# A change to a kernel

A Trainium2 kernel in raw Bass. Each change is traced through the code before it is run; then its result is given, and at the end why.

## The inputs

From the reference program:

~~~python
D_MODEL = 1024
BATCH = 1
SEQ = 512
DEPTH = 1
CHUNK = 64
CONV_CH = D_MODEL
CONV_WIDTH = 31
SG_WIDTH = D_MODEL
SG_HEADS = 8
SG_HEAD_DIM = SG_WIDTH // SG_HEADS
SG_BLOCK = 128
N_GROUPS = 4
EXPERTS_PER_GROUP = 8
N_EXPERTS = N_GROUPS * EXPERTS_PER_GROUP
TOP_K = 2
D_EXPERT = D_MODEL // 2
EXPERT_BLOCK = 256
IN_COLS = 2 * CONV_CH + 2 * SG_WIDTH + 2 * D_MODEL
EPS = 1e-6
N_HEADS_A = 8
HEAD_DIM_A = 64
N_IDX_HEADS = 16
IDX_DIM = 64
TOPK_MAX = 256
N_HEADS_B = 8
QK_NOPE_DIM = 64
QK_ROPE_DIM = 32
V_DIM_B = 64
Q_LORA = 384
KV_LORA = 256
D_MIX = N_HEADS_A * HEAD_DIM_A + N_HEADS_B * V_DIM_B
D_FF = 2816
ROPE_THETA = 10000.0
Q_BLOCK = 128
PROJ_SIZES = (
    N_HEADS_A * HEAD_DIM_A,
    HEAD_DIM_A,
    HEAD_DIM_A,
    N_IDX_HEADS * IDX_DIM,
    IDX_DIM,
    N_IDX_HEADS,
    Q_LORA,
    KV_LORA,
    QK_ROPE_DIM,
)
D_PROJ = sum(PROJ_SIZES)
_drawn_inputs = setup_inputs
def setup_inputs(seed=0):
    out = dict(first_inputs(seed))
    for name, value in second_inputs(seed + 1).items():
        if name != "x":
            out[name + "_2"] = value
    return out
def setup_inputs(seed=0):
    import zlib
    import numpy as np
    out = dict(_drawn_inputs(seed))
    spreads = {}
    factors = {'conv_ln_g': 2.897,
     'sg_ln_g': 3.708,
     'sg_ln_b': 3.307,
     'b_sg': 4.55,
     'b_router_group': 3.818,
     'b_router_expert': 4.312,
     'g_q_lat_2': 5.801,
     'g_kv_lat_2': 3.269,
     'g_ffn2_2': 3.158}
    for name, (base, spread) in spreads.items():
        noise = np.random.default_rng([zlib.crc32(name.encode()), seed]).standard_normal(out[name].shape)
        drawn = base * np.exp(spread * noise) if base else spread * noise
        out[name] = __import__('jax').numpy.asarray(drawn.astype(out[name].dtype))
    for name, factor in factors.items():
        out[name] = (out[name] * factor).astype(out[name].dtype)
    return out
~~~

## The kernel

This version passes the check below. Parts that the changes do not touch are left out, as marked.

~~~python
from contextlib import ExitStack
import numpy as np
import concourse.bass as bass
from concourse import mybir
P = 128
T = 512
TT = T // P
D = 1024
KT = D // P
EPS = 1e-6
CONV_W = 31
PAD = CONV_W - 1
# ... lines 13 to 54 left out
K_ID, K_ONE, K_UP, K_RA, K_RB = 0, 128, 256, 384, 512
# ... lines 56 to 91 left out
def program(nc, A, out):
    with ExitStack() as ctx:
# ... lines 94 to 106 left out
        sq_ = sb("sq", 2 * T)
        vec = sb("vec", 432)
        def tiles(t, n=T):
            return t[:, :].rearrange("p (k n) -> p k n", n=n)
        xT, sq = tiles(xT_), tiles(sq_)
        raw = raw_[:, :].rearrange("p (s k n) -> p s k n", s=RAW, k=CK)
        whi = whi_[:, :].rearrange("p (s k n) -> p s k n", s=SPLIT, k=CK)
        wlo = wlo_[:, :].rearrange("p (s k n) -> p s k n", s=SPLIT, k=CK)
        ident, ones = const[:, K_ID:K_ID + P], const[:, K_ONE:K_ONE + P]
        at = {}
        n_vec = 0
        for name, n in (("b_in", 48), ("conv_b", 8), ("conv_ln_g", 8), ("conv_ln_b", 8), ("b_conv_out", 8),
                        ("sg_ln_g", 8), ("sg_ln_b", 8), ("b_sg_out", 8), ("b_out", 8), ("norm_mix_g", 8),
                        ("norm_ffn_g", 8), ("norm_final_g", 8), ("g_ffn1_2", 8), ("g_mix_2", 8), ("g_ffn2_2", 8),
                        ("g_final_2", 8), ("g_q_lat_2", 3), ("g_kv_lat_2", 2)):
            at[name] = (n_vec, n)
            n_vec += n
        n_conv = n_vec
        n_vec += 8 * CONV_W
        assert n_vec <= 424
        conv_w = vec[:, n_conv:n_conv + 8 * CONV_W].rearrange("p (c j) -> p c j", j=CONV_W)
        def gain_of(name):
            o, n = at[name]
            return vec[:, o:o + n]
        def col(name, k):
            o, n = at[name]
            return vec[:, o + k:o + k + 1]
        both_gains = vec[:, 424:432]
        NR = GROUPS + EXPERTS
        wr_ = sb("w_router", KT * NR + NR)
        wr = wr_[:, 0:KT * NR].rearrange("p (k e) -> p k e", e=NR)
        br = wr_[:, KT * NR:KT * NR + NR]
        gather_row = sb("gather_row", PASSES + 2, I32)
        scatter_row = sb("scatter_row", PASSES + 2, I32)
        row_weight = sb("row_weight", PASSES + 2)
        S_PAIR, S_ODD, S_END = 0, PASSES, 2 * PASSES
        sched = sb("schedule", 2 * PASSES + EXPERTS, I32)
        g_cur = [sb(f"gather_now{b}", 1, I32) for b in range(2)]
        s_cur = [sb(f"scatter_now{b}", 1, I32) for b in range(2)]
        pos_i = sb("slot_of_token", TT * TOP, I32)
        e_int = sb("expert_of_pass", 2 * PASSES, I32)
        AR = 25600
        with ExitStack() as c1:
            hhi_ = c1.enter_context(nc.sbuf_tensor("h_hi", [P, KT * T], F32R))
            hlo_ = c1.enter_context(nc.sbuf_tensor("h_lo", [P, KT * T], F32R))
            with nc.sbuf_tensor("arena1", [P, AR], F32) as ar1:
                pass
            with ExitStack() as c2:
                ahi_ = c2.enter_context(nc.sbuf_tensor("act_hi", [P, FT * T], F32R))
                alo_ = c2.enter_context(nc.sbuf_tensor("act_lo", [P, FT * T], F32R))
                gated_ = c2.enter_context(nc.sbuf_tensor("gated", [P, 4 * T], F32))
            with nc.sbuf_tensor("arena3", [P, AR], F32) as ar3:
                pass
        with nc.sbuf_tensor("expert_input", [P, 2 * KT * T], F32) as hx_:
            pass
        hhi, hlo = tiles(hhi_), tiles(hlo_)
        ahi, alo = tiles(ahi_), tiles(alo_)
        gated = gated_[:, :].rearrange("p (s k n) -> p s k n", s=2, k=2)
        sig = tiles(ar1[:, 0:4096])
        conv = sig
        APW = PAD + T
        a_pad = ar1[:, 4096:4096 + KT * APW].rearrange("p (k n) -> p k n", n=APW)
        vtok = ar1[:, 4096:8192].rearrange("p (t d) -> p t d", d=D)
        v = tiles(ar1[:, 8448:12544])
        hF = v
        u = tiles(ar1[:, 12544:16640])
        wsg_in = ar1[:, 12544:12544 + 1024].rearrange("p (h k) -> p h k", k=P)
        ga = tiles(ar1[:, 16640:20736])
        x_tok = ar1[:, 16640:20736].rearrange("p (t d) -> p t d", d=D)
        vec_rows = ar1[:, 0:256].rearrange("p (r f) -> p r f", f=P)
        tap_rows = ar1[:, 256:1280]
        x_tok2 = ar1[:, 8448:12544].rearrange("p (t d) -> p t d", d=D)
        gb = xT
        wsgT = ar1[:, 20736:21760].rearrange("p (h q) -> p h q", q=P)
        bsg = ar1[:, 21760:22784].rearrange("p (h q) -> p h q", q=P)
        stat_mean2 = ar1[:, 23808:24320]
        conv_tmp = tiles(ar1[:, 24320:25344])
        v_squares, conv_squares = conv_tmp[:, 0, :], conv_tmp[:, 1, :]
        sg_tmp = tiles(ar1[:, 22784:23808])
        wgu = [ar1[:, o:o + 8192].rearrange("p (k w n) -> p k w n", k=KT, w=2) for o in (0, 12288)]
        wd = [ar1[:, o:o + 4096].rearrange("p (k n) -> p k n", k=4) for o in (8192, 20480)]
        h2 = tiles(hx_[:, 0:4096])
        h_tok = hx_[:, 4096:8192].rearrange("p (t d) -> p t d", d=D)
        xg = [ar1[:, 24576 + b * 512:24576 + b * 512 + 512] for b in range(2)]
        y_tok = ar1[:, 0:8192].rearrange("p (t j d) -> p t j d", t=TT, j=TOP)
        y_sum = ar1[:, 8192:12288].rearrange("p (t d) -> p t d", d=D)
        xgT = [raw_[:, b * 512:b * 512 + 512].rearrange("p (c m) -> p c m", m=P) for b in range(2)]
        h_sg = [raw_[:, 1024 + b * 256:1280 + b * 256] for b in range(2)]
        heT = [raw_[:, 1536 + b * 256:1792 + b * 256].rearrange("p (c m) -> p c m", m=P) for b in range(2)]
        y_row = [raw_[:, 2048 + b * 512:2560 + b * 512] for b in range(2)]
        psum = ctx.enter_context(nc.psum_tensor("psum", [P, 8, T], F32))
        def bank(g, m):
            return psum[:, 4 * (g % 2) + m, :]
        consts_in = sem("consts_in")
        tables_in = sem("tables_in")
        vec_in = sem("vector_rows_in")
        vec_t = sem("vectors_transposed")
        vec_r = sem("vectors_ready")
        w_raw = [sem(f"w_raw{i}") for i in range(RAW)]
        w_raw2 = [sem(f"w_raw_up{i}") for i in range(RAW)]
        w_hi = sem("w_hi_ready")
        w_lo = sem("w_lo_ready")
        w_used = sem("w_used")
        evac = [sem("psum_group_read0"), sem("psum_group_read1")]
        x_in = sem("x_in")
        sg_in = sem("w_sg_in")
        x_t = sem("x_transposed")
        x_r = sem("x_ready")
        wsg_t = sem("w_sg_transposed")
        wsg_r = sem("w_sg_ready")
        pad_r = sem("conv_pad_ready")
        eps_r = sem("eps_ready")
        sq_r = sem("square_ready")
        sq_u = sem("square_summed")
        tot_r = sem("squares_total")
        gain_r = sem("gains_ready")
        std_r = sem("root_ready")
        h_r = sem("normed_ready")
        hi_r = sem("act_hi_ready")
        lo_r = sem("act_lo_ready")
        dchain = sem("dve_step")
        conv_s = sem("conv_step")
        conv_p = sem("conv_step_of_gpsimd")
        conv_m = sem("conv_product_of_gpsimd")
        mm_r = sem("mean_summed")
        mean_r = sem("mean_ready")
        cen_r = sem("centred_ready")
        nrm_r = sem("layer_normed")
        vn_r = sem("v_ready")
        v_t = sem("v_transposed")
        vt_r = sem("v_on_tokens")
        sv_r = sem("spatial_sum_ready")
        s_r = sem("gate_product_ready")
        c_r = sem("conv_act_ready")
        m_r = sem("mix_ready")
        def group_read(eng, g):
            if g >= 0:
                eng.wait_ge(evac[g % 2], g // 2 + 1)
        chain = {"d": 0}
        def dlink(eng, ins):
            chain["d"] += 1
            ins.then_inc(dchain, 1)
            eng.wait_ge(dchain, chain["d"])
        cnt = dict.fromkeys(("sq_act", "sq_pe", "root", "inverse", "hi_act", "hi_dve", "h_dve", "x_dve"), 0)
        def square(eng, src, gain=1.0):
            if cnt["sq_act"] >= 2:
                eng.wait_ge(sq_u, cnt["sq_act"] - 1)
            eng.activation(sq[:, cnt["sq_act"] % 2, :], src, ACT.Square, scale=gain).then_inc(sq_r, 1)
            cnt["sq_act"] += 1
        def squares(eng, src, tile_wait, n=KT, gain=None):
            for k in range(n):
                tile_wait(k)
                square(eng, src[:, k, :], 1.0 if gain is None else gain[:, k:k + 1])
        def sum_squares(eng, b, n=KT):
            for k in range(n):
                eng.wait_ge(sq_r, cnt["sq_pe"] + 1)
                eng.matmul(psum[:, b, :], ones, sq[:, cnt["sq_pe"] % 2, :], start=(k == 0),
                           stop=(k == n - 1)).then_inc(sq_u, 1)
                cnt["sq_pe"] += 1
        def root(eng, b, width=D):
            eng.wait_ge(sq_u, cnt["sq_act"])
            eng.activation(stat_std[:, :], psum[:, b, :], ACT.Sqrt, bias=eps_col, scale=1.0 / width).then_inc(std_r, 1)
        def inverse(eng):
            cnt["inverse"] += 1
            eng.wait_ge(std_r, cnt["inverse"])
            dlink(eng, eng.reciprocal(stat_std[:, :], stat_std[:, :]))
# ... lines 273 to 280 left out
        def low_parts(eng, src, ks=range(KT)):
            for k in ks:
                cnt["hi_dve"] += 1
                eng.wait_ge(hi_r, cnt["hi_dve"])
# ... lines 285 to 289 left out
        def gained_low(eng, gain, ks):
            for k in ks:
                cnt["hi_dve"] += 1
                eng.wait_ge(hi_r, cnt["hi_dve"])
                eng.scalar_tensor_tensor(out=hlo[:, k, :], in0=xT[:, k, :], scalar=gain[:, k:k + 1],
                                         in1=hhi[:, k, :].bitcast(F32), op0=ALU.mult, op1=ALU.subtract).then_inc(lo_r, 1)
        def add_squares(eng, base, acc):
            eng.wait_ge(sq_r, base + 2)
            eng.tensor_tensor(acc, sq[:, 0, :], sq[:, 1, :], ALU.add).then_inc(sq_u, 2)
            for k in range(2, KT):
                eng.wait_ge(sq_r, base + k + 1)
                eng.wait_ge(sq_u, base + k)
                eng.tensor_tensor(acc, acc, sq[:, (base + k) % 2, :], ALU.add).then_inc(sq_u, 1)
        def total_squares(eng, acc, b):
            cnt["sq_pe"] += KT
            eng.wait_ge(sq_u, cnt["sq_pe"])
            eng.matmul(psum[:, b, :], ones, acc, start=True, stop=True).then_inc(tot_r, 1)
        def root_of_total(eng, dst, b):
            cnt["root"] += 1
            eng.wait_ge(tot_r, cnt["root"])
            eng.activation(dst, psum[:, b, :], ACT.Sqrt, bias=eps_col, scale=1.0 / D).then_inc(std_r, 1)
# ... lines 311 to 397 left out
        def pool_block1(pool):
# ... lines 399 to 414 left out
            add_squares(pool, KT, v_squares)
            pool.wait_ge(sq_u, 2 * KT)
            add_squares(pool, 2 * KT, conv_squares)
# ... lines 418 to 431 left out
        def pe_block1(pe):
# ... lines 433 to 455 left out
            for k in range(KT):
                mm = pe.matmul(psum[:, 0, :], ones, v[:, k, :], start=(k == 0), stop=(k == KT - 1))
# ... lines 458 to 461 left out
            total_squares(pe, v_squares, 0)
            pe.wait_ge(std_r, 2)
# ... lines 464 to 468 left out
            for k in range(KT):
                mm = pe.matmul(psum[:, 1, :], ones, conv[:, k, :], start=(k == 0), stop=(k == KT - 1))
# ... lines 471 to 488 left out
            pe.wait_ge(std_r, 3)
# ... lines 490 to 504 left out
        def act_block1(act):
# ... lines 506 to 519 left out
            root(act, 0)
# ... lines 521 to 715 left out
        h_dram = nc.dram_tensor("normed_rows", (2 * T, HALF), F32, kind="Internal").ap()
        y_dram = nc.dram_tensor("expert_rows", (2 * TOP * T, HALF), F32, kind="Internal").ap()
        SC = [0]
        def scratch(*dims):
            n = int(np.prod(dims))
            o = SC[0]
            SC[0] += n
            assert SC[0] <= 2560
            t = raw_[:, o:o + n]
            if len(dims) == 2:
                t = t.rearrange("p (a b) -> p a b", b=dims[1])
            if len(dims) == 3:
                t = t.rearrange("p (a b c) -> p a b c", b=dims[1], c=dims[2])
            return t
        lg = scratch(TT, NR)
        g_max, g_sel, g_w, v1, v2, i1, i2, den = (scratch(TT, 1) for _ in range(8))
        token_scale = scratch(TT, 1)
        g_tmp, g_hot = scratch(TT, GROUPS), scratch(TT, GROUPS)
        e_all = scratch(TT, GROUPS, PER_GROUP)
        es, e_tmp, e_hot = scratch(TT, PER_GROUP), scratch(TT, PER_GROUP), scratch(TT, PER_GROUP)
        ex = scratch(TT, GROUPS + 1)
        hot = [scratch(TT, EXPERTS) for _ in range(TOP)]
        hots, place = scratch(TT, EXPERTS), scratch(TT, EXPERTS)
        w_tok = [scratch(TT, 1) for _ in range(TOP)]
        pos_f = scratch(TT, TOP)
        n_pass, p_end, p_base = scratch(EXPERTS), scratch(EXPERTS), scratch(EXPERTS)
        NA, NPS = TT * TOP, PASSES + 2
        slot_f, pass_f, choice = scratch(TT, TOP), scratch(TT, TOP), scratch(TT, TOP)
        held = scratch(NA, 2, NPS)
        slot_hot = sq_[:, :].rearrange("p (a s) -> p a s", s=P)
        pass_hot = stat_mean[:, 0:NA * NPS].rearrange("p (a n) -> p a n", n=NPS)
        over = scratch(EXPERTS, T // CAP)
        e_of = scratch(PASSES)
        late = raw_[:, 2560:2560 + PASSES * EXPERTS].rearrange("p (n e) -> p n e", e=EXPERTS)
        pos = pos_i[:, :].rearrange("p (t j) -> p t j", j=TOP)
        def iota(n):
            return const[:, K_IOTA:K_IOTA + n]
        def load_expert(sp, e, b):
            def rows(name, k):
                src = A[name].rearrange("o e (k p) n -> (o e) p k n", p=P)
                return src[e] if isinstance(e, int) else src[bass.ds(e, 1)].rearrange("o p k n -> p (o k) n")
            sp.dma_start(wgu[b][:, :, 0, :], rows("w_expert_gate", KT)).then_inc(w_gu[b], 16)
            sp.dma_start(wgu[b][:, :, 1, :], rows("w_expert_up", KT)).then_inc(w_gu[b], 16)
            sp.dma_start(wd[b], rows("w_expert_down", 4)).then_inc(w_dn[b], 16)
        def sp_router(sp):
            wv = A["w_router_group"].rearrange("o (k p) e -> p (o k) e", p=P)
            we = A["w_router_expert"].rearrange("o (k p) e -> p (o k) e", p=P)
            with nc.allow_non_contiguous_dma(reason="router weights"):
                sp.dma_start(wr[:, :, 0:GROUPS], wv).then_inc(wr_in, 16)
                sp.dma_start(wr[:, :, GROUPS:NR], we).then_inc(wr_in, 16)
                sp.dma_start(br[:, 0:GROUPS], A["b_router_group"].to_broadcast([P, GROUPS])).then_inc(wr_in, 16)
                sp.dma_start(br[:, GROUPS:NR], A["b_router_expert"].to_broadcast([P, EXPERTS])).then_inc(wr_in, 16)
        def sp_moe(sp):
            sp.wait_ge(w_used, C_WO + 1)
            load_expert(sp, 0, 0)
            sp.wait_ge(lo_r, 4 * KT)
            load_expert(sp, 1, 1)
            for t in range(TT):
                sp.wait_ge(moe["h_tok"], t + 1)
                sp.dma_start(h_dram[2 * P * t:2 * P * (t + 1), :].rearrange("(p h) d -> p (h d)", h=2),
                             h_tok[:, t, :]).then_inc(moe["h_dram"], 16)
            sp.wait_ge(moe["h_dram"], 16 * TT)
            sp.wait_ge(moe["tables"], 1)
            with sp.Fori(1, EXPERTS // 2) as i:
                for b in range(2):
                    end = sp.value_load(sched[0:1, bass.ds(S_END + 2 * i - 2 + b, 1)], min_val=0, max_val=PASSES)
                    sp.wait_ge(moe["pass"], end + 1)
                    load_expert(sp, 2 * i + b, b)
            sp.wait_ge(moe["done"], 1)
            for t in range(TT):
                sp.dma_start(y_tok[:, t, :, :].rearrange("p j d -> p (j d)"),
                             y_dram[2 * TOP * P * t:2 * TOP * P * (t + 1), :].rearrange(
                                 "(p r) d -> p (r d)", r=2 * TOP)).then_inc(y_in[t], 16)
        def pe_moe(pe):
            pe.wait_ge(wr_in, 64)
            group_read(pe, G_WO)
            for k in range(KT):
                pe.wait_ge(h_r, KT + k + 1)
                for t in range(TT):
                    mm = pe.matmul(psum[:, 1, t * 64:t * 64 + NR], h2[:, k, t * P:(t + 1) * P], wr[:, k, :],
# ... lines 796 to 807 stand in the diff
                    pe.wait_ge(moe["h_tok"], 1)
                for k in range(KT):
                    mm = pe.transpose(psum[:, 2 + 2 * (t % 3) + k // 4, (k % 4) * P:(k % 4 + 1) * P],
                                      h2[:, k, t * P:(t + 1) * P], ident)
                mm.then_inc(moe["x_t"], 1)
            pe.wait_ge(moe["onehot"], 1)
            for t in range(TT):
                for q in range(t):
                    pe.matmul(psum[:, 1, t * 32:t * 32 + 32], ones, hots[:, q, :], start=(q == 0), stop=False)
                pe.matmul(psum[:, 1, t * 32:t * 32 + 32], const[:, K_UP:K_UP + P], hots[:, t, :], start=(t == 0),
                          stop=True)
            for t in range(TT):
                mm = pe.matmul(psum[:, 1, P:P + 32], ones, hots[:, t, :], start=(t == 0), stop=(t == TT - 1))
            mm.then_inc(moe["rank"], 1)
            pe.wait_ge(moe["pos"], 1)
            for a in range(NA):
                mm = pe.matmul(psum[:, 1, 256:256 + 2 * NPS], slot_hot[:, a, :], held[:, a, :, :].rearrange(
                    "p f n -> p (f n)"), start=(a == 0), stop=(a == NA - 1))
            mm.then_inc(moe["table"], 1)
            def turn(n, b):
                pe.wait_ge(gathered[b], 16 * (n // 2 + 1) if isinstance(n, int) else n * 8 + (16 - 8 * b))
                if not isinstance(n, int) or n >= 2:
                    pe.wait_ge(moe["x"], n - 1)
                for c in range(4):
                    mm = pe.transpose(psum[:, b, c * P:(c + 1) * P], xg[b][:, c * P:(c + 1) * P], ident)
                mm.then_inc(moe["x_t"], 1)
            def gate_up(n, b, w):
                for k in range(KT):
                    for q in range(2):
                        mm = pe.matmul(psum[q * CAP:(q + 1) * CAP, 2 + b, :].rearrange("p (w n) -> p w n", w=2),
                                       xgT[b][:, k % 4, (k // 4) * CAP:(k // 4 + 1) * CAP],
                                       wgu[w][:, k, :, q * 256:(q + 1) * 256], start=(k == 0), stop=(k == KT - 1))
                mm.then_inc(moe["gu"], 1)
            def down(n, b, w):
                for k in range(4):
                    for q in range(2):
                        mm = pe.matmul(psum[q * CAP:(q + 1) * CAP, 6 + b, :],
                                       heT[b][:, k % 2, (k // 2) * CAP:(k // 2 + 1) * CAP],
                                       wd[w][:, k, q * T:(q + 1) * T], start=(k == 0), stop=(k == 3))
                mm.then_inc(moe["pass"], 1)
            def pass_(n, b):
                pair = pe.value_load(sched[0:1, n:n + 1] if isinstance(n, int) else sched[0:1, bass.ds(S_PAIR + n, 1)],
                                     min_val=0, max_val=EXPERTS // 2 - 1)
                odd = pe.value_load(sched[0:1, S_ODD + n:S_ODD + n + 1] if isinstance(n, int)
                                    else sched[0:1, bass.ds(S_ODD + n, 1)], min_val=0, max_val=1)
                pe.wait_ge(moe["x"], n + 1)
                if not isinstance(n, int) or n >= 2:
                    pe.wait_ge(moe["y"], n - 1)
                with pe.If(odd < 1):
                    pe.wait_ge(w_gu[0], pair * 32 + 32)
                    gate_up(n, b, 0)
                with pe.Else():
                    pe.wait_ge(w_gu[1], pair * 32 + 32)
                    gate_up(n, b, 1)
                if b == 0:
                    turn(n + 1, 1)
                pe.wait_ge(moe["prod"], n + 1)
                for c in range(2):
                    mm = pe.transpose(psum[:, 4 + b, c * P:(c + 1) * P], h_sg[b][:, c * P:(c + 1) * P], ident)
                mm.then_inc(moe["h_t"], 1)
                pe.wait_ge(moe["h"], n + 1)
                with pe.If(odd < 1):
                    pe.wait_ge(w_dn[0], pair * 16 + 16)
                    down(n, b, 0)
                with pe.Else():
                    pe.wait_ge(w_dn[1], pair * 16 + 16)
                    down(n, b, 1)
            def two(i):
                turn(2 * i, 0)
                for b in range(2):
                    pass_(2 * i + b, b)
            pe.wait_ge(moe["tables"], 1)
            pe.sem_inc(moe["pass"], 1)
            two(0)
            total = pe.value_load(sched[0:1, S_END + EXPERTS - 1:S_END + EXPERTS], min_val=1, max_val=PASSES)
            with pe.Fori(1, PASSES // 2) as i:
                with pe.If(i * 2 < total):
                    two(i)
            for t in range(TT):
                pe.wait_ge(moe["sums"], t + 1)
                for k in range(KT):
                    mm = pe.transpose(psum[:, k, t * P:(t + 1) * P], y_sum[:, t, k * P:(k + 1) * P], ident)
                    if t == TT - 1:
# ... lines 891 to 897 stand in the diff
                act.wait_ge(moe["x_t"], t + 1)
                act.activation(h_tok[:, t, :], psum[:, 2 + 2 * (t % 3):4 + 2 * (t % 3), :].rearrange(
                    "p b n -> p (b n)"), ACT.Identity, scale=token_scale[:, t, :]).then_inc(moe["h_tok"], 1)
            act.wait_ge(moe["exp_in"], 2)
            act.activation(ex, ex, ACT.Exp).then_inc(moe["exp"], 1)
            def pass_(n, b):
                act.wait_ge(moe["x_t"], n + 1 + TT)
                act.activation(xgT[b], psum[:, b, :].rearrange("p (c m) -> p c m", m=P), ACT.Copy).then_inc(
                    moe["x"], 1)
            def pass2(n, b):
                act.wait_ge(moe["gu"], n + 1)
                if not isinstance(n, int) or n >= 2:
                    act.wait_ge(moe["h_t"], n - 1)
                act.activation(h_sg[b], psum[:, 2 + b, 0:256], ACT.Silu).then_inc(moe["act"], 1)
            def two(i):
                pass_(2 * i, 0)
                pass2(2 * i, 0)
                pass_(2 * i + 1, 1)
                pass2(2 * i + 1, 1)
            act.wait_ge(moe["tables"], 1)
            two(0)
            total = act.value_load(sched[0:1, S_END + EXPERTS - 1:S_END + EXPERTS], min_val=1, max_val=PASSES)
            with act.Fori(1, PASSES // 2) as i:
                with act.If(i * 2 < total):
                    two(i)
        def dve_moe(dve):
            dve.wait_ge(tables_in, 16)
            dve.tensor_tensor(both_gains, gain_of("norm_final_g"), gain_of("g_ffn1_2"), ALU.mult).then_inc(gain_r, 1)
            for k in range(KT):
                group_read(dve, G_WO + k // 4)
                dve.tensor_scalar(h2[:, k, :], xT[:, k, :], col("norm_ffn_g", k), None, ALU.mult).then_inc(h_r, 1)
            cnt["inverse"] += 1
            dve.wait_ge(std_r, cnt["inverse"])
            dve.reciprocal(token_scale.rearrange("p t o -> p (t o)"), over[:, 0, 0:TT]).then_inc(moe["scale"], 1)
            dve.wait_ge(moe["logits"], 1)
            dve.wait_ge(wr_in, 64)
            def bc(t, n):
                return t.to_broadcast([P, TT, n])
            def row(n):
                return iota(n).unsqueeze(1).to_broadcast([P, TT, n])
            def link(ins):
                dlink(dve, ins)
            def first_max(vals, n, best, where, one_hot, tmp):
                link(dve.tensor_reduce(best, vals, AX.X, ALU.max))
                link(dve.tensor_tensor(tmp, vals, bc(best, n), ALU.is_equal))
                link(dve.tensor_scalar(tmp, tmp, -99.0, 99.0, ALU.mult, ALU.add))
                link(dve.tensor_tensor(tmp, tmp, row(n), ALU.add))
                link(dve.tensor_reduce(where, tmp, AX.X, ALU.min))
                link(dve.tensor_tensor(one_hot, row(n), bc(where, n), ALU.is_equal))
            lg_ps = psum[:, 1, 0:TT * 64].rearrange("p (t e) -> p t e", e=64)[:, :, 0:NR]
            dve.wait_ge(moe["scale"], 1)
            link(dve.tensor_tensor(lg, lg_ps, bc(token_scale, NR), ALU.mult))
            link(dve.tensor_tensor(lg, lg, br.unsqueeze(1).to_broadcast([P, TT, NR]), ALU.add))
            gl = lg[:, :, 0:GROUPS]
            first_max(gl, GROUPS, g_max, g_sel, g_hot, g_tmp)
            dve.tensor_tensor(ex[:, :, 0:GROUPS], gl, bc(g_max, GROUPS), ALU.subtract).then_inc(moe["exp_in"], 1)
            link(dve.tensor_tensor(e_all, lg[:, :, GROUPS:NR].rearrange("p t (g j) -> p t g j", g=GROUPS),
                                   g_hot.unsqueeze(3).to_broadcast([P, TT, GROUPS, PER_GROUP]), ALU.mult))
            link(dve.tensor_reduce(es, e_all.rearrange("p t g j -> p t j g"), AX.X, ALU.add))
            first_max(es, PER_GROUP, v1, i1, e_hot, e_tmp)
            link(dve.scalar_tensor_tensor(out=es, in0=e_hot, scalar=FAR, in1=es, op0=ALU.mult, op1=ALU.add))
            first_max(es, PER_GROUP, v2, i2, e_hot, e_tmp)
            dve.tensor_tensor(ex[:, :, GROUPS:GROUPS + 1], v2, v1, ALU.subtract).then_inc(moe["exp_in"], 1)
            for j, i_ in enumerate((i1, i2)):
                link(dve.scalar_tensor_tensor(out=i_, in0=g_sel, scalar=float(PER_GROUP), in1=i_, op0=ALU.mult,
                                              op1=ALU.add))
                link(dve.tensor_tensor(hot[j], row(EXPERTS), bc(i_, EXPERTS), ALU.is_equal))
            dve.tensor_tensor(hots, hot[0], hot[1], ALU.add).then_inc(moe["onehot"], 1)
            dve.wait_ge(moe["exp"], 1)
            link(dve.tensor_reduce(g_w, ex[:, :, 0:GROUPS], AX.X, ALU.add))
            link(dve.tensor_scalar(den, ex[:, :, GROUPS:GROUPS + 1], 1.0, None, ALU.add))
            link(dve.tensor_tensor(den, den, g_w, ALU.mult))
            link(dve.reciprocal(w_tok[0], den))
            link(dve.tensor_tensor(w_tok[1], w_tok[0], ex[:, :, GROUPS:GROUPS + 1], ALU.mult))
            dve.wait_ge(moe["rank"], 1)
            link(dve.tensor_scalar(over, iota(T // CAP).unsqueeze(1).to_broadcast([P, EXPERTS, T // CAP]), float(CAP), None,
                                   ALU.mult))
            link(dve.tensor_tensor(over, psum[:, 1, P:P + EXPERTS].unsqueeze(2).to_broadcast([P, EXPERTS, T // CAP]),
                                   over, ALU.is_gt))
            link(dve.tensor_reduce(n_pass, over, AX.X, ALU.add))
            link(dve.tensor_tensor_scan(p_end, ones[:, 0:EXPERTS], n_pass, 0.0, ALU.mult, ALU.add))
            link(dve.tensor_tensor(p_base, p_end, n_pass, ALU.subtract))
            link(dve.tensor_scalar(p_base, p_base, float(CAP), None, ALU.mult))
            link(dve.tensor_tensor(place, psum[:, 1, 0:TT * EXPERTS].rearrange("p (t e) -> p t e", e=EXPERTS),
                                   p_base.unsqueeze(1).to_broadcast([P, TT, EXPERTS]), ALU.add))
            for j in range(TOP):
                link(dve.tensor_tensor(hot[j], hot[j], place, ALU.mult))
                link(dve.tensor_reduce(pos_f[:, :, j:j + 1], hot[j], AX.X, ALU.add))
                link(dve.tensor_scalar(choice[:, :, j:j + 1], const[:, K_TOK:K_TOK + TT].unsqueeze(2), float(TOP),
                                       j - BIG, ALU.mult, ALU.add))
            link(dve.tensor_copy(pos, pos_f))
            link(dve.tensor_scalar(e_int[:, 0:NA], pos_i[:, :], CAP - 1, None, ALU.bitwise_and))
            link(dve.tensor_scalar(e_int[:, NA:2 * NA], pos_i[:, :], CAP_BITS, None, ALU.arith_shift_right))
            flat = "p t j -> p (t j)"
            link(dve.tensor_copy(slot_f.rearrange(flat), e_int[:, 0:NA]))
            link(dve.tensor_copy(pass_f.rearrange(flat), e_int[:, NA:2 * NA]))
            for q in range(P // CAP):
                dve.tensor_tensor(slot_hot[:, :, q * CAP:(q + 1) * CAP], iota(CAP).unsqueeze(1).to_broadcast([P, NA, CAP]),
                                  slot_f.rearrange(flat).unsqueeze(2).to_broadcast([P, NA, CAP]), ALU.is_equal)
            link(dve.tensor_tensor(pass_hot, iota(NPS).unsqueeze(1).to_broadcast([P, NA, NPS]),
                                   pass_f.rearrange(flat).unsqueeze(2).to_broadcast([P, NA, NPS]), ALU.is_equal))
            dve.tensor_tensor(held[:, :, 0, :], pass_hot, choice.rearrange(flat).unsqueeze(2).to_broadcast([P, NA, NPS]),
                              ALU.mult)
            for j in range(TOP):
                ins = dve.tensor_tensor(
                    held[:, :, 1, :].rearrange("p (t j) n -> p t j n", j=TOP)[:, :, j, :],
                    pass_hot.rearrange("p (t j) n -> p t j n", j=TOP)[:, :, j, :],
                    w_tok[j].to_broadcast([P, TT, NPS]), ALU.mult)
            ins.then_inc(moe["pos"], 1)
            link(dve.tensor_tensor(late, p_end.unsqueeze(1).to_broadcast([P, PASSES, EXPERTS]),
                                   iota(PASSES).unsqueeze(2).to_broadcast([P, PASSES, EXPERTS]), ALU.is_le))
            link(dve.tensor_reduce(e_of, late, AX.X, ALU.add))
            link(dve.tensor_scalar(e_int[:, 0:PASSES], e_of, float(EXPERTS - 1), None, ALU.min))
            link(dve.tensor_scalar(sched[:, S_PAIR:S_PAIR + PASSES], e_int[:, 0:PASSES], 1, None, ALU.arith_shift_right))
            link(dve.tensor_scalar(sched[:, S_ODD:S_ODD + PASSES], e_int[:, 0:PASSES], 1, None, ALU.bitwise_and))
            link(dve.tensor_copy(sched[:, S_END:S_END + EXPERTS], p_end))
            dve.wait_ge(moe["table"], 1)
            half = const[:, K_HALF:K_HALF + 1]
            slots = psum[:, 1, 256:256 + 2 * NPS].rearrange("p (f n) -> p f n", f=2)
            link(dve.tensor_scalar(e_int[:, 0:NPS], slots[:, 0, :], BIG, None, ALU.add))
            link(dve.tensor_scalar(scatter_row[:, :], e_int[:, 0:NPS], 2.0, half, ALU.mult, ALU.add))
            link(dve.tensor_scalar(e_int[:, 0:NPS], e_int[:, 0:NPS], 1, None, ALU.arith_shift_right))
            link(dve.tensor_scalar(gather_row[:, :], e_int[:, 0:NPS], 2.0, half, ALU.mult, ALU.add))
            dve.tensor_copy(row_weight[:, :], slots[:, 1, :]).then_inc(moe["tables"], 1)
            dve.wait_ge(moe["tables"], 1)
            def pass_(n, b):
                dve.wait_ge(moe["act"], n + 1)
                dve.tensor_tensor(h_sg[b], h_sg[b], psum[:, 2 + b, 256:512], ALU.mult).then_inc(moe["prod"], 1)
                dve.wait_ge(moe["h_t"], n + 1)
                dve.tensor_copy(heT[b], psum[:, 4 + b, 0:256].rearrange("p (c m) -> p c m", m=P)).then_inc(moe["h"], 1)
                dve.wait_ge(moe["pass"], n + 2)
                if not isinstance(n, int) or n >= 2:
                    dve.wait_ge(scattered[b], (n - b) * 8)
                w = row_weight[:, n:n + 1] if isinstance(n, int) else row_weight[:, bass.ds(n, 1)]
                dve.tensor_scalar(y_row[b], psum[:, 6 + b, :], w, None, ALU.mult).then_inc(moe["y"], 1)
            for b in range(2):
                pass_(b, b)
            total = dve.value_load(sched[0:1, S_END + EXPERTS - 1:S_END + EXPERTS], min_val=1, max_val=PASSES)
            with dve.Fori(1, PASSES // 2) as i:
                with dve.If(i * 2 < total):
                    for b in range(2):
                        pass_(2 * i + b, b)
            for t in range(TT):
                dve.wait_ge(y_in[t], 16)
                dve.tensor_tensor(y_sum[:, t, :], y_tok[:, t, 0, :], y_tok[:, t, 1, :], ALU.add).then_inc(moe["sums"], 1)
            for k in range(KT):
                dve.wait_ge(moe["sum_t"], k + 1)
                dve.tensor_tensor(xT[:, k, :], xT[:, k, :], psum[:, k, :], ALU.add).then_inc(x_r, 1)
# ... lines 1046 to 1052 stand in the diff
            def gather(n, b):
                if not isinstance(n, int) or n >= 2:
                    pool.wait_ge(moe["x_t"], n - 1 + TT)
                g = gather_row[:, n:n + 1] if isinstance(n, int) else gather_row[:, bass.ds(n, 1)]
                pool.tensor_copy(g_cur[b][:, :], g).then_inc(idx_r, 1)
                first = isinstance(n, int) and n < 2
                pool.wait_ge(idx_r, 2 + n if first else 2 * n)
                pool.sem_inc(moe["begun"], 1)
                pool.indirect_dma_start(xg[b], None, h_dram[:, :], bass.IndirectOffsetOnAxis(ap=g_cur[b][:, 0:1], axis=0),
                                        bounds_check=2 * T - 1, oob_is_err=False).then_inc(gathered[b], 16)
            def scatter(n, b):
                s = scatter_row[:, n:n + 1] if isinstance(n, int) else scatter_row[:, bass.ds(n, 1)]
                if not isinstance(n, int) or n >= 2:
                    pool.wait_ge(scattered[b], (n - b) * 8)
                pool.tensor_copy(s_cur[b][:, :], s).then_inc(idx_r, 1)
                pool.wait_ge(idx_r, 2 * n + 5)
                pool.wait_ge(moe["y"], n + 1)
                pool.sem_inc(moe["begun"], 1)
                pool.indirect_dma_start(y_dram[:, :], bass.IndirectOffsetOnAxis(ap=s_cur[b][:, 0:1], axis=0), y_row[b], None,
                                        bounds_check=2 * TOP * T - 1, oob_is_err=False).then_inc(scattered[b], 16)
            gather(0, 0)
            gather(1, 1)
            def two(i):
                for b in range(2):
                    gather(2 * i + 2 + b, b)
                    scatter(2 * i + b, b)
            two(0)
            total = pool.value_load(sched[0:1, S_END + EXPERTS - 1:S_END + EXPERTS], min_val=1, max_val=PASSES)
            with pool.Fori(1, PASSES // 2) as i:
                with pool.If(i * 2 < total):
                    two(i)
            written = (total + 1) // 2 * 16
            landed = written + 16
            for b in range(2):
                pool.wait_ge(scattered[b], written)
                pool.wait_ge(gathered[b], landed)
            pool.sem_inc(moe["done"], 1)
        SQ_BEFORE, STD_BEFORE = 4 * KT, 4
        fgate_r = sem("ffn_gate_ready")
        fhi_r = sem("ffn_hi_ready")
        flo_r = sem("ffn_lo_ready")
        fscaled_r = sem("ffn_gate_scaled")
        fprod_r = sem("ffn_products_scaled")
        s2_r = sem("second_squares_read")
        var_r = sem("second_mean_scaled")
        sums = ar3[:, 24576:25088]
        sums2 = stat_mean[:, :]
        root1 = ar3[:, 25088:25600]
        over_root = stat_std[:, :].unsqueeze(1).to_broadcast([P, 2, T])
        cnt_std = (STD_BEFORE + 1, STD_BEFORE + 5 + 1)
        def sp_ffn(sp, j):
            gate = A[f"w{j + 1}_gate_2"].rearrange("o (k p) n -> p (o k) n", p=P)
            up = A[f"w{j + 1}_up_2"].rearrange("o (k p) n -> p (o k) n", p=P)
            down = A[f"w{j + 1}_down_2"].rearrange("o (k p) n -> p (o k) n", p=P)
            H = CN // 2
            def load_group(g, i=0):
                c = (g + 2 * i) * H
                cols = slice(c, c + H) if isinstance(c, int) else bass.ds(c, H)
                for k in range(4):
                    load_chunk(sp, C_UP[j] + 4 * g + k + 8 * i, (C_UP[j] + k) % RAW, gate[:, 2 * k:2 * k + 2, cols],
                               up[:, 2 * k:2 * k + 2, cols])
            with sp.Fori(0, N_UP // 2) as i:
                for g in range(2):
                    load_group(g, i)
            load_group(N_UP - 1)
            def load_down(kp, i=0):
                r = 2 * kp + 4 * i
                rows = slice(r, r + 2) if isinstance(r, int) else bass.ds(r, 2)
                for half in range(2):
                    load_chunk(sp, C_DN[j] + 2 * kp + half + 4 * i, (C_DN[j] + 2 * kp + half) % RAW,
                               down[:, rows, half * CN:half * CN + CN])
            with sp.Fori(0, N_UP // 2) as i:
                for kp in range(2):
                    load_down(kp, i)
            load_down(N_UP - 1)
        def pe_ffn(pe, j):
            mul_first(pe, C_UP[j], G_UP[j], (4 + 2 * j) * KT)
            group_read(pe, G_UP[j] - 1)
            total_squares(pe, sums, 7)
            if j == 0:
                total_squares(pe, sums2, 6)
                pe.wait_ge(s2_r, 1)
            pe.wait_ge(std_r, cnt_std[j])
# ... lines 1136 to 1163 left out
        def act_ffn(act, j, tile_wait):
# ... lines 1165 to 1183 left out
            if j == 0:
                cnt["root"] += 1
                act.wait_ge(tot_r, cnt["root"])
                act.activation(sq[:, 0, :], psum[:, 6, :], ACT.Copy).then_inc(s2_r, 1)
                act.wait_ge(var_r, 1)
                act.activation(stat_std[:, :], sq[:, 1, :], ACT.Sqrt, bias=eps_col, scale=1.0 / D).then_inc(std_r, 1)
# ... lines 1190 to 1200 left out
        def dve_ffn(dve, j):
# ... lines 1202 to 1233 left out
            def roots():
# ... lines 1235 to 1237 left out
                cnt["inverse"] += 1
                dve.wait_ge(std_r, cnt["inverse"])
                dlink(dve, dve.reciprocal(root1, root1))
                dve.wait_ge(s2_r, 1)
                dlink(dve, dve.tensor_tensor(sq[:, 1, :], sq[:, 0, :], root1, ALU.mult))
                dve.tensor_tensor(sq[:, 1, :], sq[:, 1, :], root1, ALU.mult).then_inc(var_r, 1)
# ... lines 1244 to 1299 left out
        pT_buf = [sq[:, 0, :], sq[:, 1, :], mixb[:, CKV, :], mixb[:, CKV + 1, :]]
# ... lines 1301 to 1386 left out
        def pe_mix(pe):
# ... lines 1388 to 1390 left out
            pe.wait_ge(std_r, STD_BEFORE + 3)
# ... lines 1392 to 1459 left out
        def act_mix(act):
# ... lines 1461 to 1475 left out
            root(act, 5, QL)
# ... lines 1477 to 1484 left out
            root(act, 6, KVL)
# ... lines 1486 to 1680 left out
        def pool_mix(pool):
            pool.wait_ge(tables_in, 16)
            pool.wait_ge(sq_u, SQ_BEFORE + 3 * KT)
# ... lines 1684 to 1727 left out
        def act_last(act):
            act_ffn(act, 1, lambda k: group_read(act, G_MO + k // 4))
            squares(act, xT, lambda k: group_read(act, G_DN[1] + k // 4))
            root(act, 7)
# ... lines 1732 to 1749 left out
        def _(pool):
            pool_block1(pool)
            pool_moe(pool)
            add_squares(pool, SQ_BEFORE, sums)
            add_squares(pool, SQ_BEFORE + KT, sums2)
            add_squares(pool, SQ_BEFORE + 2 * KT, sums)
            pool_mix(pool)
            add_squares(pool, SQ_BEFORE + 3 * KT + 5, sums)
# ... lines 1758 to 1800 left out
~~~

## The check

Each version is built for the chip and then run in the instruction-level simulator with its race detector on. The run must end, and the outputs must be finite and agree with the reference within bounds. A version can fail by a data race, a semaphore race, a deadlock, NaN or inf, wrong values, a read of memory that it has not written, or a refusal by the build. The simulator fills memory that was never written with NaN and refuses most reads of bytes that still belong to an earlier tile.

## Change 1, to the kernel above

~~~diff
--- before.py
+++ after.py
@@ -796,12 +796,12 @@
                                    start=(k == 0 and t == 0), stop=(k == KT - 1 and t == TT - 1))
                 if k == KT - 1:
                     mm.then_inc(moe["logits"], 1)
-                pe.wait_ge(sq_r, cnt["sq_pe"] + 1)
-                for t in range(TT):
-                    mm = pe.matmul(psum[:, 0, t:t + 1], sq[:, cnt["sq_pe"] % 2, t * P:(t + 1) * P], ones[:, 0:1],
-                                   start=(k == 0 and t == 0), stop=(k == KT - 1 and t == TT - 1))
-                mm.then_inc(sq_u, 1)
-                cnt["sq_pe"] += 1
+            cnt["sq_pe"] += KT
+            pe.wait_ge(sq_u, cnt["sq_pe"])
+            for t in range(TT):
+                mm = pe.matmul(psum[:, 0, t:t + 1], v_squares[:, t * P:(t + 1) * P], ones[:, 0:1], start=(t == 0),
+                               stop=(t == TT - 1))
+            mm.then_inc(tot_r, 1)
             group_read(pe, G_WO + 1)
             for t in range(TT):
                 if t == 3:
@@ -891,7 +891,8 @@
                         mm.then_inc(moe["sum_t"], 1)
         def act_moe(act):
             squares(act, xT, lambda k: group_read(act, G_WO + k // 4))
-            act.wait_ge(sq_u, cnt["sq_act"])
+            cnt["root"] += 1
+            act.wait_ge(tot_r, cnt["root"])
             act.activation(over[:, 0, 0:TT], psum[:, 0, 0:TT], ACT.Sqrt, bias=eps_col, scale=1.0 / D).then_inc(std_r, 1)
             act.wait_ge(moe["scale"], 1)
             for t in range(TT):
@@ -1046,7 +1047,9 @@
         def pool_moe(pool):
             pool.wait_ge(s_r, HEADS_SG)
             pool.wait_ge(lo_r, 2 * KT)
-            pool.wait_ge(std_r, 3)
+            pool.wait_ge(sq_u, 3 * KT)
+            add_squares(pool, 3 * KT, v_squares)
+            pool.wait_ge(std_r, 4)
             pool.memset(ar1[:, 24576:25600], 0.0).then_inc(idx_r, 1)
             pool.wait_ge(moe["tables"], 1)
             pool.wait_ge(moe["h_dram"], 16 * TT)
~~~

### Trace

1. The diff, in order.
 - `pe_moe`: the per-`k` `sq_r` wait and the four matmuls from `sq` into bank 0 go. After the `k` loop, one `sq_u` wait and four matmuls read `v_squares` into bank 0, columns 0 to 3, and increment `tot_r`.
 - `act_moe`: the wait before the Sqrt moves from `sq_u` to `tot_r`, and `cnt["root"]` is advanced.
 - `pool_moe`: `std_r` 3 is replaced by `sq_u >= 3*KT`, `add_squares(pool, 3 * KT, v_squares)` and `std_r` 4, ahead of the memset of `ar1[:, 24576:25600]`.

2. Square counts. The constant `SQ_BEFORE` is `4 * KT` = 32. Block 1 uses 8 squares for the first norm, then `add_squares(pool, KT, v_squares)` and `add_squares(pool, 2 * KT, conv_squares)`, which gives 24. The MoE's squares are numbers 25 to 32. The pool waits for `sq_u` 24, then `sq_r` 26, and adds both halves of `sq` with `then_inc(sq_u, 2)`, giving 26. At k=2 it waits `sq_r` 27 and `sq_u` 26; at k=5, 30 and 29; at k=7, 32 and 31, and it leaves `sq_u` at 32. Can ACT starve? Its square number 27 (`cnt["sq_act"]` 26) waits `sq_u >= 25`, met by the first add; square 32 waits 30, met after k=5. There is no cycle here. The slot `(24 + k) % 2` agrees with ACT's `cnt["sq_act"] % 2`.

3. PE and ACT counters. Does the sequence of `tot_r` stay aligned? PE's `cnt["sq_pe"] += KT` goes from 24 to 32, and the wait for 32 is met in step 2. `tot_r` had two increments in block 1 (v and conv), so this one makes 3, and ACT's `cnt["root"]` becomes 3 as well. In the second layer's feed-forward the totals continue at 4 through the same counters. `std_r` gets its fourth value from this Sqrt, matching `STD_BEFORE` = 4. The sequence closes.

4. Bank 0 matmuls. The stationary operand is `v_squares[:, t*128:(t+1)*128]`, 128 by 128 fp32 in SBUF; the moving operand is `ones[:, 0:1]`. The output is `[128, 1]` at column t. `start` holds only at t=0. The Trainium skill's PSUM page states that such a start clears the whole bank's bits, so columns 1 to 3 are overwritten at their first write. Each column gets the cross-partition sum of the already added tiles, which is the intended value. ACT reads after `tot_r`, and matmuls complete in program order, so the last increment covers all four.

5. Pool operands. `tensor_tensor` on GpSimd works on `sq` and `ar1`, both SBUF, so no PSUM operand appears. The in-place adds are separated by `sq_u` waits, as each k waits for the preceding increment.

6. The memset against the new accumulator. `conv_tmp = tiles(ar1[:, 24320:25344])` with 512 columns a tile places `v_squares` at columns 24320 to 24831 of `ar1`. The memset covers 24576 to 25599, so it overlaps 24576 to 24831. It now waits for `std_r` 4, which follows `tot_r` 3, which follows PE's last read of `v_squares`. That overlap is ordered.

7. Who else owns columns 24320 to 24831 at this time? The expert weights are laid over the same arena: `wd = [ar1[:, o:o + 4096]... for o in (8192, 20480)]`. For buffer 1 this is columns 20480 to 24575. The overlap with `v_squares` is 24320 to 24575, that is 256 fp32 columns, the first 256 tokens of the accumulator.

8. When is `wd[1]` written? In `sp_moe`: `sp.wait_ge(w_used, C_WO + 1)`, `load_expert(sp, 0, 0)`, `sp.wait_ge(lo_r, 4 * KT)`, `load_expert(sp, 1, 1)`. The third transfer of that call is `sp.dma_start(wd[b], ...).then_inc(w_dn[b], 16)`, with b=1. The wait for `h_tok` comes only afterwards. Does `lo_r >= 32` come after the squares are summed? `pe_ffn` passes `(4 + 2 * j) * KT` as its base for j=0, so 32 low parts precede the feed-forward, and the MoE's printed code makes none. With the projections of block 1 (input, conv out, gate out, final out), the fourth group of eight is the operand of the final projection. Its products must exist before `group_read(act, G_WO + k // 4)` lets ACT square `xT`. Thus `lo_r` 32 is reached before the first MoE square. The other wait, `w_used` at `C_WO + 1`, marks only the first chunk of the final projection.

9. Could another wait order that transfer with the new accesses? The pool's new path waits for `s_r`, `lo_r` 16, `sq_u` and `sq_r`. PE's path waits for `wr_in`, `evac`, `h_r` and `sq_u`. None is `w_dn[1]`, which PE first awaits in `pass_`. SP in turn waits for nothing on `sq_u`, `tot_r` or `std_r` before `load_expert(sp, 1, 1)`. Issue times do not help either: the Trainium skill's DMA page says that data is known to have landed only when the completion semaphore has its full count. So the DMA write of columns 24320 to 24575 is unordered with the pool's eight-tile accumulation and with PE's reads at t=0 and t=1.

10. Was the address safe earlier? In block 1 `v_squares` was consumed before `std_r` 2, long before the mix's low parts, so the early weight load met an idle region. The old MoE summed directly from `sq`, outside `ar1`. The new use revives the region after it has been given to the weights. The opposite damage also exists: if the DMA lands first, the pool overwrites part of expert 1's down weights.

11. Weighing. Counters, bank use and the memset hold. The overlap in steps 7 to 9 is met in every schedule, because no semaphore path joins the two sides. Wrong values would follow as well, but the unordered accesses are the first thing a race detector meets. The forecast is a data race on `ar1` columns 24320 to 24575 between the expert 1 down-weight load and `v_squares`.

Verdict before the run: it fails with a data race (chance of passing: 4 in 100).

### Result

The version failed with a data race.

~~~text
RaceCondition: Single-core race (core 0)
WRITE(arena1) without proper synchronization with prior op WRITE(arena1) that updates moe_down_in1 to 16, but this WRITE only waited on moe_down_in1 >= 0. The prior op is SDMA packets on HWDGE queue of SP (qSPDynamicHW) engines 0,1,2,3,4,5,6,7,8,9,10,11,12,13,14,15 (#87 on engine 0).
Prior Instruction I-210 :  SP DMACopy out=[dt.float32@arena1_set+20480:[[25600, 128], [1024, 4], [1, 1024]]] in=[dt.float32@in_w_expert_down_dram_set+524288:[[1024, 128], [131072, 4], [1, 1024]]] queue=qSPDynamicHW mode=Copy oob_is_err=True cce_op=AluOpType.bypass single_packet=False ant_dge_precooked=True  update:S[moe_down_in1]+=16
Current Instruction I-914 :  PL TensorTensor out=[dt.float32@arena1_set+24320:[[25600, 128], [1, 512]]] in=[dt.float32@sq_set:[[1024, 128], [1, 512]], dt.float32@sq_set+512:[[1024, 128], [1, 512]]] op=AluOpType.add  update:S[square_summed]+=2
~~~

## Trying a fix

Step 9 found this: the down-weight DMA I-210 on `moe_down_in1` fills columns 20480 to 24575, and pool's add I-914 starts at 24320 having waited on no count of it. Needed is a free accumulator: `conv_squares` at 24832 suffices, with `std_r` 3 kept first.

~~~diff
--- before.py
+++ after.py
@@ -800,5 +800,5 @@
             pe.wait_ge(sq_u, cnt["sq_pe"])
             for t in range(TT):
-                mm = pe.matmul(psum[:, 0, t:t + 1], v_squares[:, t * P:(t + 1) * P], ones[:, 0:1], start=(t == 0),
+                mm = pe.matmul(psum[:, 0, t:t + 1], conv_squares[:, t * P:(t + 1) * P], ones[:, 0:1], start=(t == 0),
                                stop=(t == TT - 1))
             mm.then_inc(tot_r, 1)
@@ -1049,5 +1049,6 @@
             pool.wait_ge(lo_r, 2 * KT)
             pool.wait_ge(sq_u, 3 * KT)
-            add_squares(pool, 3 * KT, v_squares)
+            pool.wait_ge(std_r, 3)
+            add_squares(pool, 3 * KT, conv_squares)
             pool.wait_ge(std_r, 4)
             pool.memset(ar1[:, 24576:25600], 0.0).then_inc(idx_r, 1)
~~~

Columns 24832 to 25343 lie above both weight buffers and inside the range that the old memset wrote after the same `s_r`, `lo_r` and `std_r` 3 waits, so earlier uses there are finished. The memset still follows PE's reads through `std_r` 4. Both sides name the same tile and no count changes; the extra wait cannot deadlock, as `std_r` 3 belongs to block 1. A fault hidden in left-out lines remains the main risk. Chance of passing: 90 in 100.

The patched version passed the check.

The run confirms that `conv_squares`, with its one added wait, passes the check; the patched version was not run on a chip. It cures the fault, because the accumulator and the down weights no longer share a column, and the early load and the whole change stay. The `std_r` 3 wait was not tested alone. A later `load_expert(sp, 1, 1)`, ordered after PE's reads, should also mend it but would give up the early load; it was not run.

## Why change 1 failed

The deciding rule is the one that step 9 takes from the DMA page: data has landed only at the full semaphore count. Before the change the MoE's squares never entered the arena, and the memset began just past `wd[1]`. A chip could be harmed: a load landing first loses weights to the adds, and one landing between the first add and PE's reads spoils sums; only a load landing after PE's reads is harmless. The run does not show which of these a chip would meet.

The trace in hindsight. The forecast was right, and steps 7 to 9 decided it; they hold. Step 11's "Wrong values would follow as well" is too strong: a load that lands after PE's reads leaves the values right, and the run stopped at the race before any values were compared.

Step 8's claim that `lo_r` 32 is reached before the first MoE square rests on left-out lines; the message places the SP load as the prior operation. Step 3's two earlier `tot_r` increments also rest partly on left-out lines; the conv total is not printed.

Step 10 named the opposite damage, the Pool overwriting down weights. It has the same cause, and the patched version lacks it, because its accumulator lies outside `wd[1]`.

To carry over. When a change reuses an earlier phase's scratch in a shared arena, compare its column range with every prefetch destination of the later phase, and find the semaphore wait that orders any overlap.
